# A change to a kernel

A Trainium2 kernel in Tile. Each change is traced through the code before it is run; then its result is given, and at the end why.

## The inputs

From the reference program:

~~~python
D_MODEL = 1024
BATCH = 1
SEQ = 512
DEPTH = 2
GRID_W = 64
CTX_LEN = 256
EPS = 1e-6
F_GROUPS = 4
F_GROUP_DIM = D_MODEL // 16
F_WIDTH = F_GROUPS * F_GROUP_DIM
M_HEADS = 4
M_HEAD_DIM = 3 * D_MODEL // 32
M_WIDTH = M_HEADS * M_HEAD_DIM
M_CHUNK = 64
K_CONV = 5
A_HEADS = 4
A_NOPE = 64
A_ROPE = 32
A_V = 3 * D_MODEL // 32
A_WIDTH = A_HEADS * A_V
Q_LORA = D_MODEL // 4
KV_LORA = D_MODEL // 8
Q_BLOCK = 128
ROPE_THETA = 10000.0
MLP_HIDDEN = 4 * D_MODEL
IN_WIDTHS = (F_WIDTH, M_WIDTH, M_WIDTH, M_WIDTH, M_WIDTH, 4 * M_HEADS, Q_LORA, KV_LORA, A_ROPE)
IN_WIDTH = F_WIDTH + 4 * M_WIDTH + 4 * M_HEADS + Q_LORA + KV_LORA + A_ROPE
MIX_WIDTH = F_WIDTH + M_WIDTH + A_WIDTH
HEAD_DIM = 64
A_Q_HEADS = 8
A_KV_HEADS = 2
B_GROUPS = ((128, 1), (512, 4), (2048, 16))
B_HEADS = 4
N_B = len(B_GROUPS)
D_FF = 4 * D_MODEL
A_Q_W = A_Q_HEADS * HEAD_DIM
A_KV_W = A_KV_HEADS * HEAD_DIM
B_W = B_HEADS * HEAD_DIM
IN_W = sum(IN_SIZES)
_drawn_inputs = setup_inputs
def setup_inputs(seed=0):
    out = dict(first_inputs(seed))
    for name, value in second_inputs(seed + 1).items():
        if name != "x":
            out[name + "_2"] = value
    return out
def setup_inputs(seed=0):
    import zlib
    import numpy as np
    out = dict(_drawn_inputs(seed))
    spreads = {}
    factors = {'g_norm1': 8.0,
     'g_norm2': 4.667,
     'g_mlstm': 8.0,
     'g_q_norm': 8.0,
     'g_kv_norm': 8.0,
     'g_final': 3.007,
     'g_mix_2': 4.308,
     'q_norm_a_2': 8.0,
     'k_norm_a_2': 8.0,
     'q_norm_b_2': 8.0,
     'k_norm_b_2': 8.0}
    for name, (base, spread) in spreads.items():
        noise = np.random.default_rng([zlib.crc32(name.encode()), seed]).standard_normal(out[name].shape)
        drawn = base * np.exp(spread * noise) if base else spread * noise
        out[name] = __import__('jax').numpy.asarray(drawn.astype(out[name].dtype))
    for name, factor in factors.items():
        out[name] = (out[name] * factor).astype(out[name].dtype)
    return out
~~~

## The kernel

This version passes the check below. Parts that the changes do not touch are left out, as marked.

~~~python
from contextlib import ExitStack
import numpy as np
import concourse.bacc as bacc
import concourse.bass as bass
import concourse.tile as tile
from concourse import mybir
from concourse.bass_utils import run_bass_kernel_spmd
F32 = mybir.dt.float32
F32R = mybir.dt.float32r
BF16 = mybir.dt.bfloat16
AF = mybir.ActivationFunctionType
ALU = mybir.AluOpType
AX = mybir.AxisListType
EPS = 1e-6
NEG = -1e30
DEPTH = 2
ROW, COL = 32, 64
SWAP8 = [i ^ 8 for i in range(32)]
SWAP16 = [i ^ 16 for i in range(32)]
HALVES = (slice(0, 256), slice(256, 512))
NORM = -0.5 / 1024
class Cols:
    def __init__(self):
        self.parts, self.at, self.n = [], {}, 0
    def add(self, name, a):
        a = np.asarray(a)
        assert a.shape[0] == 128 and a.ndim == 2, (name, a.shape)
        self.at[name] = (self.n, a.shape[1])
        self.parts.append(a)
        self.n += a.shape[1]
    def array(self):
        return np.ascontiguousarray(np.concatenate(self.parts, axis=1))
def feature_cols(v):
    return np.asarray(v).reshape(-1, 128).T
def units(w):
    k, m = w.shape
    return np.ascontiguousarray(w.reshape(k // 128, 128, m // 128, 128).transpose(2, 1, 0, 3))
def drain(g):
    for _ in g:
        pass
def by_classes(t):
    return t.rearrange("p (r u) -> p r u", r=4)
def cut(t, H, classes):
    return by_classes(t)[:, :, H.start // 4:H.stop // 4] if classes else t[:, H]
def weave(a, b, na, nb):
    credit = 0.0
    for _ in a:
        credit += nb / na
        while credit >= 1:
            credit -= 1
            if next(b, None) is None:
                credit = -1e9
        yield True
    for _ in b:
        yield True
class Stream:
    def __init__(self, name, n, v, x, t):
        self.name, self.n, self.v, self.x, self.t = name, n, v, x, t
        self.sums, self.wsums, self.h, self.r = {}, {}, [], {}
class Kernel:
    def __init__(self, nc, tc, st, d, at):
        self.nc, self.tc, self.d, self.at = nc, tc, d, at
        pool = lambda name, bufs, **k: st.enter_context(tc.tile_pool(name=name, bufs=bufs, **k))
        self.const = pool("const", 1)
        self.xp = pool("xp", 1)
        self.wp = pool("wp", 2)
        self.main = pool("main", 1)
        self.bank, self.rotate, self.early = "pm", False, []
        self.pending = []
        self.bg, self.rounds_done, self.pace, self.credit = iter(()), 0, 0, 0
        self.ps = pool("ps", 2, space=bass.MemoryType.PSUM)
        self.dram = pool("dram", 1, space=bass.MemoryType.DRAM)
        self.n_split = self.n_project = 0
    def col(self, name, i=0, n=1, rows=slice(0, 128)):
        o, m = self.at[name]
        assert i + n <= m
        return self.cols[rows, o + i:o + i + n]
    def psum(self, tag, shape):
        return self.ps.tile(shape, F32, tag=tag, name=tag, bufs=2)
    def new(self, tag, shape, name, dt=F32):
        if tag in MAIN:
            return self.main.tile(list(shape), dt, tag=tag, name=name, bufs=MAIN[tag])
        return self.pool.tile(list(shape), dt, tag=tag, name=name, bufs=self.bufs[tag])
    def split(self, hi, lo, src, eng=None):
        nc = self.nc
        nc.scalar.copy(out=hi, in_=src)
        (eng or nc.vector).tensor_tensor(out=lo, in0=src, in1=hi.bitcast(F32), op=ALU.subtract)
    def weights(self, src, nk, nm=128, dve=False, extra=None):
        nc = self.nc
        raw = self.wp.tile([128, nk, nm], F32, tag="raw", name="raw", bufs=3)
        nc.sync.dma_start(out=raw.rearrange("p (a k) m -> p a k m", a=src.shape[1]) if len(src.shape) == 4 else raw, in_=src)
        if extra:
            hi, lo = (self.new(extra, [128, nk, nm], "w3", F32R) for _ in range(2))
        else:
            hi = self.wp.tile([128, nk, nm], F32R, tag="whi", name="whi", bufs=2)
            lo = self.wp.tile([128, nk, nm], F32R, tag="wlo", name="wlo", bufs=2)
        self.split(hi, lo, raw, nc.vector if dve else nc.gpsimd)
        return hi, lo
    def mm3(self, out, w, xs, ks=None, wide=False):
        nc = self.nc
        hi, lo = w
        n, wide = len(xs), wide or out.shape[-1] > 256
        for i, (xh, xl) in enumerate(xs):
            k = ks[i] if ks else i
            nc.tensor.matmul(out, hi[:, k], xh, start=i == 0, stop=False)
            nc.tensor.matmul(out, hi[:, k], xl, start=False, stop=False)
            if wide:
                nc.tensor.matmul(out, lo[:, k], xh, start=False, stop=i == n - 1)
        if not wide:
            for i, (xh, xl) in enumerate(xs):
                nc.tensor.matmul(out, lo[:, ks[i] if ks else i], xh, start=False, stop=i == n - 1)
    def rsqrt(self, out, mean_ps, scale, tmp, eps=EPS, sq=None):
        nc = self.nc
        p = mean_ps.shape[0]
        nc.scalar.activation(out=tmp, in_=mean_ps, func=AF.Ln, scale=scale, bias=(self.eps if eps == EPS else self.eps2)[:p])
        nc.scalar.activation(out=tmp, in_=tmp, func=AF.Exp, scale=-0.5)
        sq = out if sq is None else sq
        nc.scalar.activation(out=sq, in_=tmp, func=AF.Square)
        nc.vector.scalar_tensor_tensor(out=mean_ps, in0=mean_ps, scalar=eps / scale, in1=sq, op0=ALU.add, op1=ALU.mult)
        nc.vector.scalar_tensor_tensor(out=out, in0=mean_ps, scalar=-3.0 / scale, in1=tmp, op0=ALU.add, op1=ALU.mult)
    def sigmoid(self, out, x, t=None):
        nc = self.nc
        nc.scalar.activation(out=out, in_=x, func=AF.Abs)
        if t is not None:
            nc.vector.tensor_scalar(out=t, in0=x, scalar1=0.0, scalar2=None, op0=ALU.min)
        nc.scalar.activation(out=out, in_=out, func=AF.Exp, scale=-1.0)
# ... lines 127 to 133 left out
    def load_consts(self):
        nc, d = self.nc, self.d
        c = self.const
        self.cols = c.tile([128, d["cols"].shape[1]], F32, name="cols")
        nc.sync.dma_start(out=self.cols, in_=d["cols"])
        self.ident = c.tile([128, 128], F32, name="ident")
        nc.sync.dma_start(out=self.ident, in_=d["ident"])
        self.eps = c.tile([128, 1], F32, name="eps")
        nc.vector.memset(self.eps, EPS)
        self.eps2 = c.tile([128, 1], F32, name="eps2")
        nc.vector.memset(self.eps2, EPS * EPS)
        self.tiny = c.tile([128, 1], F32, name="tiny")
        nc.vector.memset(self.tiny, 1e-19)
        self.ones = c.tile([128, 128], F32, name="ones")
        nc.vector.memset(self.ones, 1.0)
    def silu_c(self):
# ... lines 150 to 152 left out
        self.svec = s = t.tile([128, 24], F32, name="svec")
# ... lines 154 to 156 left out
        self.hot = t.tile([128, 2, 32], F32, name="hot")
# ... lines 158 to 162 left out
    def new_mod(self, name, nv):
        return self.const.tile([128, nv, 48], F32, name=name)
    def mod_cols(self, mod, ps, bias, at, nb, nv):
        nc = self.nc
        sb = self.new("t", [128, 128 * nb], "gsb")
        nc.scalar.copy(out=sb, in_=ps)
        pt = self.psum("pt", [128, nb, 128])
        for b in range(nb):
            nc.tensor.transpose(pt[:, b], sb[:, 128 * b:128 * b + 128], self.ident)
        cols = pt.rearrange("p b (q e) -> p q b e", e=32)
        bia = self.col(bias, at, 4 * nb).rearrange("p (q b) -> p q b", b=nb)
        for v in range(nv):
            nc.vector.tensor_tensor(out=mod[:, v, at:at + 4 * nb].rearrange("p (q b) -> p q b", b=nb),
                                    in0=cols[:, :, :, v], in1=bia, op=ALU.add)
    def gemv_now(self, r, src, out, tag, start, stop):
        nc = self.nc
        for k in range(8):
# ... lines 180 to 183 left out
            else:
                g = []
                for e in range(2):
                    t = self.wp.tile([128, 512], F32, tag=("g", "ga")[e], name="g", bufs=2)
# ... lines 188 to 192 left out
            yield True
    def gemvs_now(self, mod, rounds, src, bias):
        ps = self.psum("p2", [128, 4, 256])
        for i, r in enumerate(rounds):
            yield from self.gemv_now(r, src, ps[:, i], None, i % 2 == 0, i % 2 == 1)
            if i % 2:
                for j in (i - 1, i):
                    self.mod_cols(mod, ps[:, j], bias, 8 * rounds[j], 2, 2)
    def gemv_later(self, mod, r, src, bias, vs):
        nc = self.nc
        for hf in range(2):
            sums = self.psum("p2", [128, 2, 512])
            for k in range(8):
                g = self.wp.tile([128, 512], F32, tag="g", name="g", bufs=2)
                nc.sync.dma_start(out=g, in_=src[r, k][:, 512 * hf:512 * hf + 512])
                for j, v in enumerate(vs):
                    a = sums[:, j]
                    sk = self.svec[:, 8 * v + k:8 * v + k + 1]
                    if k == 0:
# ... lines 212 to 215 left out
            acc = [self.wp.tile([128, 512], F32, tag="ga", name="ga", bufs=2) for _ in vs]
            for j, a in enumerate(acc):
                nc.scalar.copy(out=a, in_=sums[:, j])
            ps = self.psum("pt", [128, 128])
            for q in range(4):
                for j, a in enumerate(acc):
                    nc.tensor.matmul(ps[32 * q:32 * q + 32], self.hot[:, j], a[:, 128 * q:128 * q + 128],
                                     start=j == 0, stop=j == len(acc) - 1, tile_position=(0, 32 * q))
            self.mod_cols(mod, ps, bias, 8 * r + 4 * hf, 1, len(vs))
        self.rounds_done += 1
    def later(self, rounds):
        for a in rounds:
            yield from self.gemv_later(*a)
    def tick(self):
        self.credit += self.pace
        while self.credit >= 1:
            self.credit -= 1
            next(self.bg, None)
    def until(self, n):
        while self.rounds_done < n:
            next(self.bg)
    def gain(self, name, g, sc):
        a = self.const.tile([128, 8], F32, name=name)
        self.nc.vector.scalar_tensor_tensor(out=a, in0=sc, scalar=1.0, in1=g, op0=ALU.add, op1=ALU.mult)
        self.nc.vector.tensor_scalar(out=a, in0=a, scalar1=NORM, scalar2=None, op0=ALU.mult)
        return a
    def times(self, name, g, c):
        t = self.const.tile([128, g.shape[-1]], F32, name=name)
        self.nc.vector.tensor_scalar(out=t, in0=g, scalar1=c, scalar2=None, op0=ALU.mult)
        return t
    def norm_tag(self, s, H):
        if H.stop - H.start == s.n:
            return s.t
        return next((t for t in ("nt", "of") if t in self.bufs), s.t)
    def norm_add(self, s, k, w=None, H=None):
        nc = self.nc
        H = H or slice(0, s.n)
        n = H.stop - H.start
        sums = s.sums if w is None else s.wsums
        if k == 0 and H.start == 0:
            sums["all"] = self.new("m", [128, s.n], "acc")
        sq = self.new(self.norm_tag(s, H), [128, n], "sq")
        acc, x = sums["all"][:, H], s.x[k][:, H]
        if w is None:
            nc.scalar.activation(out=sq, in_=x, func=AF.Square)
        else:
            nc.vector.scalar_tensor_tensor(out=sq, in0=x, scalar=w[:, k:k + 1], in1=x, op0=ALU.mult, op1=ALU.mult)
        if k == 0:
            sums[k, H.start] = sq
        elif k == 1:
            nc.vector.tensor_tensor(out=acc, in0=sums.pop((0, H.start)), in1=sq, op=ALU.add)
        else:
            nc.vector.tensor_tensor(out=acc, in0=acc, in1=sq, op=ALU.add)
    def norm_r(self, s, weighted=False, H=None):
        nc = self.nc
        H = H or slice(0, s.n)
        n = H.stop - H.start
        ps = self.psum("pt", [128, n])
        sums = s.wsums if weighted else s.sums
        nc.tensor.matmul(ps, self.ones, sums["all"][:, H], start=True, stop=True)
        t = self.new(self.norm_tag(s, H), [128, n], "v")
        if H.start == 0:
            s.r[weighted] = self.new("m", [128, s.n], "r")
        r = s.r[weighted]
        self.rsqrt(r[:, H], ps, 1.0 / 1024, t, EPS * EPS if weighted else EPS)
        return r
    def scaled(self, out, x, a, r, classes):
        if classes:
            out = by_classes(out)
            x, r = (t.rearrange("p (u r) -> p r u", r=4) for t in (x, r))
        self.nc.vector.scalar_tensor_tensor(out=out, in0=x, scalar=a, in1=r, op0=ALU.mult, op1=ALU.mult)
    def h_tile(self, s, k):
        if s.n == 512:
            t = self.new("h", [128, 2, 512], "h", F32R)
        elif "hc" in self.bufs:
            t = self.new("hc", [128, 2, 256], "h", F32R)
        else:
            t = self.new("W", [128, 2, 256], "h", F32R)
        return t[:, 0], t[:, 1]
    def norm_mod(self, s, a, sh, r=None, classes=False):
        r = self.norm_r(s) if r is None else r
        s.h = []
        for k in range(8):
            s.h.append(self.h_tile(s, k))
            self.mod_block(s, k, a, sh, r, slice(0, s.n), classes)
            yield True
    def mod_block(self, s, k, a, sh, r, H, classes=False):
        nc = self.nc
        y = self.new(s.t, [128, H.stop - H.start], "y")
        self.scaled(y, s.x[k][:, H], a[:, k:k + 1], r[:, H], classes)
        hi, lo = (cut(t, H, classes) for t in s.h[k])
        if classes:
            y = by_classes(y)
        nc.scalar.activation(out=hi, in_=y, func=AF.Identity, bias=sh[:, k:k + 1])
        nc.vector.scalar_tensor_tensor(out=lo, in0=y, scalar=sh[:, k:k + 1], in1=hi.bitcast(F32), op0=ALU.add, op1=ALU.subtract)
    def norm_halves(self, *args, **k):
        drain(self.norm_steps(*args, **k))
    def norm_steps(self, s, a, sh, weighted=False, classes=False):
        s.h = [self.h_tile(s, k) for k in range(8)]
        for H in HALVES:
            for k in range(8):
                if k == SKEW and H.start == 0:
                    self.norm_r(s, weighted, HALVES[1])
                self.mod_block(s, k, a, sh, s.r[weighted], H, classes)
                yield True
    def skewed(self, ws, xs, classes=False):
        for j, H in enumerate(HALVES):
            part = [(cut(h, H, classes), cut(l, H, classes)) for h, l in xs]
            for i, w in enumerate(ws):
                t = j * len(ws) + i
                if t == 2:
                    two = self.psum("p2", [128, 2, 512])
                ps = two[:, t % 2, 0:256] if t in (2, 3) else self.psum("pt" if t == 5 else "pm", [128, 256])
                self.mm3(ps, w, part, wide=WIDE)
                yield i, H, ps
    def head(self, src, xs, extra, classes=False):
        return self.skewed([self.weights(src[i], 8, extra=None if i else extra) for i in range(SKEWED)], xs, classes)
    def tail(self, s, src, xs, ga, norm, hook, extra):
        m0 = 8 - SKEWED
        for i, H, ps in self.skewed([self.weights(src[m], 8, extra=extra if m == 7 else None) for m in range(m0, 8)], xs):
            self.residual(s, m0 + i, ps, ga, H)
            norm(s, m0 + i, H=H)
            if m0 + i == 7 and H.start == 0:
                hook()
    def project(self, src, xs, n, nk=8):
        self.n_project += 1
        if self.early:
            w = self.early.pop(0)
        else:
            w = self.weights(src, nk, dve=self.dve_split(), extra="w3" if self.rotate and self.n_project % 3 == 0 else None)
        ps = self.psum(self.bank, [128, n])
        self.mm3(ps, w, xs)
        self.flush()
        self.tick()
        return ps
    def flush(self):
        while self.pending:
            self.pending.pop(0)()
    def dve_split(self):
        self.n_split += 1
        return self.split_every and self.n_split % self.split_every == 0
    def residual(self, s, m, ps, ga, H=slice(None), classes=False):
        nc, x = self.nc, s.x[m][:, H]
        if classes:
            t = self.new("t", [128, 512], "xc")
            nc.vector.scalar_tensor_tensor(out=by_classes(t), in0=by_classes(ps),
                                           scalar=ga[:, m:m + 1], in1=x.rearrange("p (u r) -> p r u", r=4), op0=ALU.mult, op1=ALU.add)
            nc.scalar.copy(out=x, in_=t)
        else:
            nc.vector.scalar_tensor_tensor(out=x, in0=ps, scalar=ga[:, m:m + 1], in1=x, op0=ALU.mult, op1=ALU.add)
    def mlp(self, ss, up, down, gas, norm=None, aside=None, head=False, hook=None, classes=False):
        norm = norm or self.norm_add
        lead = 0 if len(ss) == 1 else LEAD
        for c in range(4):
            hid = [[] for _ in ss]
            for i in range(8):
                if head and c == 0 and i < SKEWED:
                    if i == 0:
                        s, = ss
                        hid[0] += [self.hid_tile(s) for _ in range(SKEWED)]
                        for e, H, ps in self.head(up, s.h, "w3", classes):
                            self.relu2(s, ps, [cut(t, H, classes) for t in hid[0][e]])
                    continue
                if c == 0 and i < lead:
                    if i == 0:
                        ws = [self.weights(up[e], 8) for e in range(lead)]
                        for s, hs in zip(ss, hid):
                            for w in ws:
                                self.up(s, w, hs)
                    continue
                w = self.weights(up[8 * c + i], 8, dve=self.dve_split())
                for s, hs in zip(ss, hid):
                    self.up(s, w, hs)
                self.tick()
            last = c == 3
            for turn in reversed(list(zip(ss, hid, gas))) if last else (None,):
                for m in range(8 - SKEWED if hook and last else 8):
                    w = self.weights(down[8 * c + m], 8, dve=self.dve_split())
                    for s, hs, ga in (turn,) if last else zip(ss, hid, gas):
                        ps = self.psum("pm", [128, s.n])
                        self.mm3(ps, w, hs)
                        self.residual(s, m, ps, ga, classes=classes and c == 0)
                        if last:
                            norm(s, m)
                    self.tick()
                    if aside and last and s is ss[0]:
                        next(aside)
        if hook:
            self.tail(s, down[24:32], hs, ga, norm, hook, "w3")
    def up(self, s, w, hs):
        ps = self.psum("pm", [128, s.n])
        self.mm3(ps, w, s.h)
        hs.append(self.hid_tile(s))
        self.relu2(s, ps, hs[-1])
    def hid_tile(self, s):
        if s.n == 512:
            return [self.new("W", [128, s.n], "hid", F32R) for _ in range(2)]
        two = self.new("Wc", [128, 2, s.n], "hid", F32R)
        return two[:, 0], two[:, 1]
    def relu2(self, s, ps, out):
        nc, n = self.nc, ps.shape[-1]
        hi, lo = out
        r = self.new(s.t, [128, n], "relu")
        nc.scalar.activation(out=r, in_=ps, func=AF.Relu)
        q = self.new(s.t, [128, n], "relu2")
        nc.scalar.activation(out=q, in_=r, func=AF.Square)
        if len(hi.shape) == 3:
            r, q = by_classes(r), by_classes(q)
        nc.scalar.activation(out=hi, in_=r, func=AF.Square)
        nc.vector.tensor_tensor(out=lo, in0=q, in1=hi.bitcast(F32), op=ALU.subtract)
    def load_consts1(self, pool):
        nc, d = self.nc, self.d
        def get(name, dt=F32):
            t = pool.tile(list(d[name].shape), dt, name=name)
            nc.sync.dma_start(out=t, in_=d[name])
            return t
# ... lines 432 to 439 left out
        self.sel2 = pool.tile([128, 64], F32R, name="sel2")
# ... lines 441 to 444 left out
        for ps in ps_list:
# ... lines 446 to 451 left out
        pm = self.psum("pt", [128, n])
        for i, sq in enumerate(sqs):
# ... lines 454 to 457 left out
        for raw, g in zip(raws, gains):
# ... lines 459 to 464 left out
    def latents(self, s, l, full, ctx, o):
        nc, d, n, hs = self.nc, self.d, s.n, s.h
        src = d["w1_in"][l]
        keep = ctx is None
        nk = n if keep else n + 256
        R = slice(64, 96)
        ps = self.project(src[0], hs, n)
        G = self.new("r3", [16, nk], "G")
# ... lines 473 to 481 left out
        ps = self.project(src[1], hs, n)
# ... lines 483 to 489 left out
        if full:
# ... lines 491 to 493 left out
            gq = self.const.tile([128, 2], F32, name=f"gq{l}{s.name}")
# ... lines 495 to 498 left out
    def first_projections(self, s, l, full, ctx, o):
# ... lines 500 to 509 left out
        VA = []
        (lh, ll), = lat
        wh, wl = (w[:, 0, 256:640] for w in wkv)
        for b in range(nb):
            ps = self.psum("pm", [128, 384])
            B = slice(128 * b, 128 * b + 128)
# ... lines 516 to 523 left out
        if keep:
            s.kept = {"G": self.dram.tile([16, n], F32, name=f"kG{l}"), "kA": self.dram.tile([4, 96, n], F32, name=f"kkA{l}"),
                      "VA": self.dram.tile([nb, 128, 384], F32, name=f"kVA{l}"), "VM": self.dram.tile([nb, 128, 384], F32, name=f"kVM{l}")}
# ... lines 527 to 557 left out
    def rope(self, out, ps, cos, sin, swap, n, rows):
        nc = self.nc
        sh = self.new("t", [128, n], "rope_s")
        nc.vector.stream_shuffle(sh[rows], ps, swap)
        nc.vector.tensor_tensor(out=out, in0=ps, in1=cos, op=ALU.mult)
        nc.gpsimd.tensor_tensor(out=sh[rows], in0=sh[rows], in1=sin, op=ALU.mult)
        nc.vector.tensor_tensor(out=out, in0=out, in1=sh[rows], op=ALU.add)
# ... lines 565 to 579 left out
    def token_major(self, s, pieces, outs):
        nc, n = self.nc, s.n
        t = self.new(s.t, [128, n], "vt")
        for H, ps in pieces:
            nc.scalar.copy(out=t[:, H], in_=ps)
        def rest():
            pt = self.psum("pt", [128, n // 128, 128])
            for b in range(n // 128):
                nc.tensor.transpose(pt[:, b], t[:, 128 * b:128 * b + 128], self.ident)
            for b in range(n // 128):
                nc.vector.tensor_copy(out=outs[b], in_=pt[:, b])
        self.pending.append(rest)
    def conv_projections(self, s, l, full, o):
        n = s.n
        o["qk"] = qk = self.dram.tile([768, n], F32, name=f"qk{l}{s.name}")
        for b in range(6) if full else range(3, 6):
            ps = self.project(self.d["w1_in"][l][4 + b], s.h, n)
            self.conv_silu(s, l, b, ps, qk[128 * b:128 * b + 128])
            yield True
    def value_projections(self, s, l, ctx, o):
        nc, n = self.nc, s.n
        VM = [self.new("V", [128, 384], "VM") for _ in range(n // 128)]
# ... lines 602 to 616 left out
    def out_gates(self, s, l, o):
        nc, n, hs = self.nc, s.n, s.h
        o["so"] = []
        for j in range(3):
            ps = self.project(self.d["w1_in"][l][15 + j], hs, n)
            g = self.new("m" if s.name == "x" else "so", [128, n], "mo")
            self.sigmoid(g, ps, self.new(s.t, [128, n], "mo_t"))
            o["so"].append(g)
            yield True
    def put_y(self, s, ys, i, src, tokens=slice(None)):
        if s.name == "c":
            self.nc.sync.dma_start(out=s.y[i][:, tokens], in_=src)
        else:
            if ys[i] is None:
                t = self.new("h", [128, 2, s.n], "y2", F32R)
                ys[i] = t[:, 0], t[:, 1]
            self.split(ys[i][0][:, tokens], ys[i][1][:, tokens], src)
    def fourier(self, s, l, ys):
# ... lines 635 to 648 left out
        V = []
# ... lines 650 to 661 left out
        ps = self.psum("pm", [1, 2, 128])
# ... lines 663 to 666 left out
        for i in range(2):
            pa, pb = self.psum("pm", [128, 512]), self.psum("pm", [128, 512])
            A, B = pa[:, 0:half + 1], pb[:, 0:half - 1]
# ... lines 670 to 682 left out
    def mla(self, s, o, ya):
# ... lines 684 to 688 left out
        for half in range(n // 256):
            PT = {}
            for h in range(4):
                P = []
                for b in range(2):
                    Q = slice(256 * half + 128 * b, 256 * half + 128 * b + 128)
# ... lines 695 to 720 left out
            H = slice(256 * half, 256 * half + 256)
# ... lines 722 to 724 left out
    def softmax(self, ps, nk):
        nc = self.nc
        nm = self.new("c1", [128, 1], "nm")
        nc.vector.tensor_reduce(out=nm, in_=ps, axis=AX.X, op=ALU.max, negate=True)
        P = self.new("r3", [128, nk], "P")
        z = self.new("c1", [128, 1], "z")
        nc.scalar.activation(out=P, in_=ps, func=AF.Exp, bias=nm, accum_out=z)
        rz = self.new("c1", [128, 1], "rz")
        nc.vector.reciprocal(out=rz, in_=z)
        nc.vector.tensor_scalar(out=P, in0=P, scalar1=rz, scalar2=None, op0=ALU.mult)
        return P
    def gate_rows(self, s, l, G):
# ... lines 737 to 757 left out
        for dr in range(2):
            P = slice(32 * dr, 32 * dr + 32)
            im = ic = 0.0
            for a, e in segs:
                S = slice(a, e) if dr == 0 else slice(e - 1, a - 1 if a else None, -1)
# ... lines 763 to 784 left out
    def mlstm(self, s, l, o, ctx, rows_cc, ys):
# ... lines 786 to 803 left out
        acc, late = {}, iter(())
        def seen(Q, p, dr, kk):
            return slice(0, 256) if p != Q or kk == dr else slice(128 * kk, 128 * kk + 128)
        def scores(Q, p, dirs, W):
            cQ = slice(256 * Q, 256 * Q + 256)
            for h in range(4):
# ... lines 810 to 813 left out
                for dr in dirs:
                    rp = self.psum("pt", [128, 2, 256])
                    D = self.new("ta", [128, 2, 256], "D")
                    w = self.new("W", [128, 2, 256], "W")
                    for kk in range(2):
# ... lines 819 to 823 left out
                        T = seen(Q, p, dr, kk)
# ... lines 825 to 831 left out
        def values(Q, p, dirs, W, ends):
            for j in (3, 0, 1, 2):
                for dr in dirs:
                    if (Q, dr) not in acc:
                        acc[Q, dr] = self.psum("p2", [128, 4, 256])
                    for i, kk in enumerate((dr, 1 - dr)):
                        T = seen(Q, p, dr, kk)
# ... lines 839 to 844 left out
        for Q in range(nq):
# ... lines 846 to 849 left out
            for p in order:
                dirs = [dr for dr in range(2) if p in sets[dr]]
                W = {}
# ... lines 853 to 857 left out
    def chain(self, *steps):
        for x in steps:
            yield from x
    def mlstm_out(self, s, l, o, Q, acc, negm, ys):
        nc = self.nc
        cQ = slice(256 * Q, 256 * Q + 256)
        H = {}
# ... lines 865 to 876 left out
        H0, sq = H[0], H[1]
# ... lines 878 to 889 left out
    def mixers1(self, s, l, ctx, tail=iter(()), o=None, out=None):
        o, ya, ys = {} if o is None else o, [], [None] * 8
        drain(self.latents(s, l, True, ctx, o))
        def projections():
            if "qk" not in o:
                yield from self.conv_projections(s, l, True, o)
            yield from self.value_projections(s, l, ctx, o)
            yield from self.out_gates(s, l, o)
            if s.name == "x":
                yield from self.fourier(s, l, ys)
        steps = (3 if "qk" in o else 9) + 3 + (5 if s.name == "x" else 0)
        fill = projections()
        for _ in range(SPACER):
            next(fill)
        rc = self.gate_rows(s, l, o["G"])
        drain(self.first_projections(s, l, True, ctx, o))
        rec = self.mlstm(s, l, o, ctx, rc, ys)
        def rest():
            if s.name == "c":
                yield from self.fourier(s, l, ys)
            for j in range(3):
                self.put_y(s, ys, 5 + j, ya[j])
                yield True
            if out:
                o["out"] = out(ys)
                for _ in range(8 - HELD):
                    next(o["out"])
                    yield True
        if s.name == "x":
            both = self.chain(self.mla(s, o, ya), (next(rec) for _ in range(WITH[0])))
            drain(weave(fill, both, steps - SPACER, 10 + WITH[0]))
            drain(weave(rest(), rec, WITH[1], 27 - WITH[0]))
        else:
            first = weave(fill, self.mla(s, o, ya), steps - SPACER, 5)
            drain(weave(first, tail, steps - SPACER, AHEAD))
            for _ in self.bg:
                pass
            drain(weave(weave(rest(), rec, 8, 10), tail, 10, 14 - AHEAD))
        self.bank = "pm"
        return ys
    def keys1(self, s, l):
        o = {}
        yield from self.latents(s, l, False, None, o)
        yield from self.conv_projections(s, l, False, o)
        yield from self.first_projections(s, l, False, None, o)
        yield from self.value_projections(s, l, None, o)
    def out1(self, s, l, ys, ga, k0, k1, H=None):
        H = H or slice(0, s.n)
        xs = [(ys[k][0][:, H], ys[k][1][:, H]) for k in (0, 1, 5, 6, 7, 2, 3, 4)[k0:k1]]
        nk = k1 - k0
        some = 8 // nk
        for i in range(8):
            if i % some == 0:
                w = self.weights(self.d["w1_out"][l][i:i + some, :, k0:k1].rearrange("a p k m -> p a k m"), some * nk, dve=self.dve_split())
            ps = self.psum(self.bank, [128, H.stop - H.start])
            self.mm3(ps, w, xs, range(i % some * nk, i % some * nk + nk), wide=True)
            self.residual(s, i, ps, ga, H)
            if k1 == 8:
                self.norm_add(s, i, H=H)
            self.tick()
            yield True
    def read_y(self, s):
        ys = []
        for i in range(8):
            t = self.new("t", [128, s.n], "yc")
            self.nc.sync.dma_start(out=t, in_=s.y[i])
            two = self.new("W", [128, 2, s.n], "yc", F32R)
            self.split(two[:, 0], two[:, 1], t)
            ys.append((two[:, 0], two[:, 1]))
        return ys
    def load_consts2(self, pool):
        nc, d = self.nc, self.d
        def get(name, dt=F32):
            t = pool.tile(list(d[name].shape), dt, name=name)
            nc.sync.dma_start(out=t, in_=d[name])
            return t
        self.rope2 = get("rope2")
        self.dmask = get("dmask", BF16)
        self.bd64 = pool.tile([128, 128], F32R, name="bd64r")
        t = self.new("t", [128, 128], "bd64")
        nc.sync.dma_start(out=t, in_=d["bd64"])
        nc.vector.tensor_copy(out=self.bd64, in_=t)
    def head_block(self, pieces, l, kind, tab):
        nc = self.nc
        raw = self.new("t", [128, 512], "hraw")
# ... lines 975 to 977 left out
        for H, ps in pieces:
# ... lines 979 to 997 left out
    def head_gains(self):
        nc = self.nc
        self.hg = self.const.tile([128, 32], F32, name="hg")
        nc.vector.tensor_scalar(out=self.hg, in0=self.col("hgain", 0, 32), scalar1=-0.5 / 64, scalar2=None, op0=ALU.mult)
        q = self.hg.rearrange("p (l t g) -> p l t g", l=2, g=4)[:, :, :, 0:2]
        nc.vector.tensor_scalar(out=q, in0=q, scalar1=0.125, scalar2=None, op0=ALU.mult)
    def gqa(self, q, k, V, outs):
        nc = self.nc
        for u in range(4):
            t = self.new("of", [128, 512], "oa")
            for half in range(2):
                P = []
                for b in range(2):
                    Q = slice(256 * half + 128 * b, 256 * half + 128 * b + 128)
                    ps = self.psum("p2", [128, 2, 512])
                    for e in range(2):
                        E = slice(64 * e, 64 * e + 64)
# ... lines 1015 to 1027 left out
                PT = []
# ... lines 1029 to 1045 left out
    def dilated(self, u, q, k, V, outs):
        nc = self.nc
        t = self.new("of", [128, 512], "ob")
        for half in range(2):
            PT = []
            for e in range(2):
                E = slice(64 * e, 64 * e + 64)
                P = []
                for b in range(2):
                    r = 2 * half + b
                    Q = slice(128 * r, 128 * r + 128)
# ... lines 1057 to 1088 left out
            for g in (1, 2):
                for b in range(2):
                    B = slice(128 * b, 128 * b + 128)
                    for e in range(2):
                        nc.tensor.matmul(acc[64 * e:64 * e + 64, B], V(1 + 2 * g + u, 2 * half + b)[:, 64 * e:64 * e + 64],
                                         PT[3 * e + 2][:, g - 1, B], start=False, stop=g == 2 and b == 1, tile_position=(0, 64 * e))
            nc.scalar.copy(out=t[:, 256 * half:256 * half + 256], in_=acc)
            yield True
        outs.append(t)
    def mixers2(self, s, l, ga, hook, aside):
        nc, d, hs = self.nc, self.d, s.h
        src = d["w2_in"][l]
        all_ = lambda ps: [(slice(0, 512), ps)]
        proj = lambda i: self.project(src[i], hs, 512)
        vt = [self.new("V", [128, 3, 128], "V2") for _ in range(10)]
        V = lambda i, b: vt[(4 * i + b) // 3][:, (4 * i + b) % 3]
        put = lambda i, ps: self.token_major(s, ps, [V(i, b) for b in range(4)])
        some = [[] for _ in range(SKEWED)]
        for e, H, ps in self.head(src, hs, "P"):
            some[e].append((H, ps))
        ka = self.head_block(some[0], l, 1, 0)
        put(0, some[1])
        qa = [self.head_block(some[2 + i] if 2 + i < SKEWED else all_(proj(2 + i)), l, 0, 0) for i in range(4)]
        qb, kb, of = {}, {}, []
        def dil_proj(u):
            for g in range(3):
                kb[g, u] = self.head_block(all_(proj(6 + 6 * g + u)), l, 3 + 2 * g, 1)
                yield True
                qb[g, u] = self.head_block(all_(proj(8 + 6 * g + u)), l, 2 + 2 * g, 1)
                yield True
                put(1 + 2 * g + u, all_(proj(10 + 6 * g + u)))
                if g == 2:
                    self.flush()
                yield True
# ... lines 1123 to 1125 left out
        def gate(i):
            for b in range(2):
                ps = proj(24 + 8 * b + i)
                g = self.new("m", [128, 512], "gs")
                self.sigmoid(g, ps, self.new("t", [128, 512], "gt"))
                gates[i, b] = g
                yield True
        def gates_ahead():
            yield from gate(0)
            yield from gate(1)
# ... lines 1136 to 1140 left out
            self.split(hi, lo, t)
            os.append((hi, lo))
        mixed = []
        for i in range(8):
            if i + 2 < 8:
                drain(gate(i + 2))
            w = self.weights(d["w2_br"][l][i], 6)
            ga_, gb = gates[i, 0], gates[i, 1]
            pa = self.psum("pt", [128, 512])
            self.mm3(pa, w, os[0:4], [0, 1, 2, 3])
            nc.vector.tensor_tensor(out=ga_, in0=pa, in1=ga_, op=ALU.mult)
            pb = self.psum("pt", [128, 512])
            self.mm3(pb, w, os[4:6], [4, 5])
            nc.vector.tensor_tensor(out=gb, in0=pb, in1=gb, op=ALU.mult)
# ... lines 1155 to 1161 left out
            self.residual(s, i, ps, ga)
            self.norm_add(s, i)
        self.tail(s, d["w2_out"][l], mixed, ga, self.norm_add, hook, "P")
MAIN = {"h": 8, "W": 16, "t": 6, "m": 6}
BUFS_C = {"tc": 8, "ta": 3, "dv": 1, "hk": 5, "hq": 5, "V": 6, "r3": 5, "cu": 2, "ya": 4, "cc": 1, "H": 2, "c1": 12, "w3": 2, "so": 3}
BUFS_X = {"ta": 3, "hk": 4, "hq": 4, "V": 10, "r3": 4, "cu": 1, "ya": 3, "cc": 1, "H": 2, "c1": 8}
BUFS_M = {"hc": 8, "Wc": 8, "tc": 8, "r3": 1, "hk": 4, "V": 4, "cu": 2, "ct": 8}
BUFS_MLP = {"w3": 2, "nt": 8}
BUFS_B = {"qk": 12, "of": 6, "V": 10, "P": 3, "c1": 12}
def context(K, pool, bufs):
    K.pool, K.bufs = pool, bufs
    ct = [K.new("ct" if "ct" in bufs else ("hk", "hq")[k % 2], [128, 256], f"ct{k}") for k in range(8)]
    for k in range(8):
        K.nc.sync.dma_start(out=ct[k], in_=K.d["ctx"][k])
    return Stream("c", 256, 1, ct, "tc")
def build(nc, tc, d, at, out):
    with ExitStack() as st:
        K = Kernel(nc, tc, st, d, at)
        K.split_every = 0
# ... lines 1181 to 1189 left out
        X = Stream("x", 512, 0, [K.xp.tile([128, 512], F32, name=f"x{k}") for k in range(8)], "t")
        ydram = K.dram.tile([8, 128, 256], F32, name="ydram")
        C = None
        with tc.tile_pool(name="const1", bufs=1) as c1:
            with tc.tile_pool(name="ctx", bufs=1) as pool:
                ps = [K.psum("pt", [128, 256]) for _ in range(2)]
                first = K.chain(*(K.gemv_now(r, d["w1_mod"][0], ps[r], "h", True, True) for r in range(2)))
                for _ in range(START[0]):
                    next(first)
                C = context(K, pool, BUFS_C)
# ... lines 1200 to 1203 left out
                for i in range(START[0], 16):
                    if i == START[1]:
                        K.early = [K.weights(d["w1_in"][0][j], 8) for j in range(START[2])]
                    next(first)
                    if i % 8 == 7:
                        K.mod_cols(mod1[0], ps[i // 8], "bmod0", 8 * (i // 8), 2, 2)
                def load_x():
                    for k in range(8):
                        nc.sync.dma_start(out=X.x[k], in_=d["x"][k])
                        K.norm_add(X, k)
                        yield True
# ... lines 1215 to 1220 left out
                def ahead():
                    yield from K.norm_mod(X, K.gain("a10x", K.col("g10", 0, 8), mod(mod1, 0, 0, 1)), mod(mod1, 0, 0, 0))
                    yield from K.conv_projections(X, 0, True, o)
# ... lines 1224 to 1229 left out
            for l in range(2):
                with tc.tile_pool(name=f"x{l}", bufs=1) as pool:
                    K.pool, K.bufs = pool, BUFS_X
                    K.pace = PACE[1] if l == 0 else PACE[2]
                    def out_fa(ys):
                        K.until(0 if l == 0 else 6)
                        yield from K.out1(X, l, ys, mod(mod1, l, 0, 2), 0, 5)
                    o = o if l == 0 else {}
                    ys = K.mixers1(X, l, kept, o=o, out=out_fa)
                    drain(o["out"])
                    yc = K.read_y(C) if l == 0 else None
                    for H in HALVES:
                        drain(K.out1(X, l, ys, mod(mod1, l, 0, 2), 5, 8, H))
                        if H.start == 0:
                            K.norm_r(X, H=H)
                a = K.gain(f"a2{l}x", K.col(f"g2{l}", 0, 8), mod(mod1, l, 0, 4))
                with tc.tile_pool(name=f"m{l}", bufs=1) as pool:
                    ss = [X]
                    K.pool, K.bufs = pool, BUFS_MLP if l else BUFS_M
                    if l == 0:
                        C = context(K, pool, BUFS_M)
                    steps = K.norm_steps(X, a, mod(mod1, l, 0, 3), classes=l == 1)
                    if l:
                        drain(steps)
# ... lines 1254 to 1261 left out
                        def next_c():
                            K.until(2)
                            a = K.gain("a11c", K.col("g11", 0, 8), mod(mod1, 1, 1, 1))
                            drain(K.norm_mod(C, a, mod(mod1, 1, 1, 0)))
                            yield True
                            yield True
                            yield from K.keys1(C, 1)
# ... lines 1269 to 1275 left out
                    else:
                        wf = K.const.tile([128, 8], F32, name="wf")
                        gf = K.col("gfin", 0, 8)
                        nc.vector.tensor_tensor(out=wf, in0=gf, in1=gf, op=ALU.mult)
                        nc.vector.tensor_scalar(out=wf, in0=wf, scalar1=EPS, scalar2=None, op0=ALU.add)
                        weighted = lambda s, k, H=None: K.norm_add(s, k, wf, H)
                        def hook():
                            K.until(8)
                            K.pace = 0
                            K.norm_r(X, True, HALVES[0])
                        K.mlp(ss, d["w1_up"][l], d["w1_down"][l], gas, weighted, head=True, hook=hook, classes=True)
                        a = K.gain("b10", K.col("gmix0", 0, 8), mod(mod2, 0, 0, 1))
                        nc.vector.tensor_tensor(out=a, in0=a, in1=gf, op=ALU.mult)
                        K.norm_halves(X, a, mod(mod2, 0, 0, 0), True)
                        def finish():
                            for k in range(8):
                                K.norm_add(X, k)
                                yield True
                            r = K.norm_r(X)
                            gr = K.times("gr", gf, NORM)
                            for k in range(8):
                                K.scaled(X.x[k], X.x[k], gr[:, k:k + 1], r, False)
                                yield True
        with tc.tile_pool(name="const2", bufs=1) as c2:
            K.load_consts2(c2)
            hook = lambda: K.norm_r(X, H=HALVES[0])
            for l in range(2):
              with ExitStack() as blk:
                with tc.tile_pool(name=f"b{l}", bufs=1) as pool:
# ... lines 1305 to 1311 left out
                pool = K.pool = blk.enter_context(tc.tile_pool(name=f"mb{l}", bufs=1))
                K.bufs = BUFS_MLP
                a = K.gain(f"b2{l}", K.col(f"gmlp{l}", 0, 8), mod(mod2, l, 0, 4))
                K.norm_halves(X, a, mod(mod2, l, 0, 3))
                write = lambda s, k: nc.sync.dma_start(out=out[k], in_=s.x[k])
                K.mlp([X], d["w2_up"][l], d["w2_down"][l], [mod(mod2, l, 0, 5)], write if l else None, head=True, hook=None if l else hook)
                if l == 0:
                    K.until(18)
                    a = K.gain("b11", K.col("gmix1", 0, 8), mod(mod2, 1, 0, 1))
                    K.norm_halves(X, a, mod(mod2, 1, 0, 0))
SKEW = 3
SKEWED = 3
HELD = 2
START = (2, 14, 2)
AHEAD = 14
WITH = (6, 8)
LEAD = 1
WIDE = False
PACE = (2.0, 0, 0, 1.6, 1.6, 0, 1.6)
BANK = "pm"
SPACER = 1
def shape_constants():
# ... lines 1334 to 1372 left out
    for g in range(2):
        G = slice(64 * g, 64 * g + 64)
# ... lines 1375 to 1404 left out
def packed(v):
    return v.reshape(v.shape[:-1] + (4, 3, 32)).swapaxes(-3, -2).reshape(v.shape)
def pack_inputs(i):
# ... lines 1408 to 1414 left out
    for l in range(DEPTH):
# ... lines 1416 to 1431 left out
        for g, perm in gains:
            g = g[order] if perm else g
            hg += [np.tile(g, 2), np.tile(g[np.arange(64) ^ 16], 2)]
# ... lines 1435 to 1471 left out
def kernel(**inputs):
    arrays, at = pack_inputs({k: np.asarray(v) for k, v in inputs.items()})
    arrays.update(shape_constants())
    nc = bacc.Bacc("TRN2", target_bir_lowering=False, num_devices=1, dynamic_dma_scratch_size=1024)
    d = {k: nc.dram_tensor("in_" + k, list(a.shape), mybir.dt.from_np(a.dtype), kind="ExternalInput").ap() for k, a in arrays.items()}
    out = nc.dram_tensor("out_0", [8, 128, 512], F32, kind="ExternalOutput").ap()
    with tile.TileContext(nc) as tc:
        build(nc, tc, d, at, out)
    r = run_bass_kernel_spmd(nc, [{"in_" + k: a for k, a in arrays.items()}], core_ids=[0])
    y = np.asarray(r.results[0]["out_0"]).reshape(1024, 4, 128)
    return np.ascontiguousarray(y.transpose(2, 1, 0)).reshape(1, 512, 1024)
~~~

## The check

Each version is built for the chip and then run in the instruction-level simulator with its race detector on. The run must end, and the outputs must be finite and agree with the reference within bounds. A version can fail by a data race, a semaphore race, a deadlock, NaN or inf, wrong values, a read of memory that it has not written, or a refusal by the build. The simulator fills memory that was never written with NaN and refuses most reads of bytes that still belong to an earlier tile. Tile gives a tile its slot at its first write; tiles of one tag take their slots in the order in which the code first writes them, while other ready work may be reordered; a deadlock over slots is found when the kernel is built.

## Change 1, to the kernel above

~~~diff
--- before.py
+++ after.py
@@ -66,6 +66,7 @@
         self.wp = pool("wp", 2)
         self.main = pool("main", 1)
         self.bank, self.rotate, self.early = "pm", False, []
+        self.sums_in_psum = False
         self.pending = []
         self.bg, self.rounds_done, self.pace, self.credit = iter(()), 0, 0, 0
         self.ps = pool("ps", 2, space=bass.MemoryType.PSUM)
@@ -254,13 +255,21 @@
         sums = s.sums if w is None else s.wsums
         if k == 0 and H.start == 0:
             sums["all"] = self.new("m", [128, s.n], "acc")
-        sq = self.new(self.norm_tag(s, H), [128, n], "sq")
+            sums["ps"] = self.psum("pt", [128, s.n]) if self.sums_in_psum else None
         acc, x = sums["all"][:, H], s.x[k][:, H]
+        ps = sums["ps"]
+        if ps is not None and k == 0:
+            sq = ps[:, H]
+        else:
+            sq = self.new(self.norm_tag(s, H), [128, n], "sq")
         if w is None:
             nc.scalar.activation(out=sq, in_=x, func=AF.Square)
         else:
             nc.vector.scalar_tensor_tensor(out=sq, in0=x, scalar=w[:, k:k + 1], in1=x, op0=ALU.mult, op1=ALU.mult)
-        if k == 0:
+        if ps is not None:
+            if k:
+                nc.vector.tensor_tensor(out=acc if k == 7 else ps[:, H], in0=ps[:, H], in1=sq, op=ALU.add)
+        elif k == 0:
             sums[k, H.start] = sq
         elif k == 1:
             nc.vector.tensor_tensor(out=acc, in0=sums.pop((0, H.start)), in1=sq, op=ALU.add)
@@ -270,14 +279,19 @@
         nc = self.nc
         H = H or slice(0, s.n)
         n = H.stop - H.start
-        ps = self.psum("pt", [128, n])
+        whole = n == s.n
+        if H.start == 0:
+            s.rps = self.psum("pt", [128, s.n])
+            if whole:
+                s.r[weighted] = self.new("m", [128, s.n], "r")
+            else:
+                s.r[weighted] = s.rps
+        ps = s.rps[:, H]
         sums = s.wsums if weighted else s.sums
         nc.tensor.matmul(ps, self.ones, sums["all"][:, H], start=True, stop=True)
         t = self.new(self.norm_tag(s, H), [128, n], "v")
-        if H.start == 0:
-            s.r[weighted] = self.new("m", [128, s.n], "r")
         r = s.r[weighted]
-        self.rsqrt(r[:, H], ps, 1.0 / 1024, t, EPS * EPS if weighted else EPS)
+        self.rsqrt(r[:, H], ps, 1.0 / 1024, t, EPS * EPS if weighted else EPS, None if whole else self.new(self.norm_tag(s, H), [128, n], "v2"))
         return r
     def scaled(self, out, x, a, r, classes):
         if classes:
@@ -299,9 +313,10 @@
             s.h.append(self.h_tile(s, k))
             self.mod_block(s, k, a, sh, r, slice(0, s.n), classes)
             yield True
-    def mod_block(self, s, k, a, sh, r, H, classes=False):
-        nc = self.nc
-        y = self.new(s.t, [128, H.stop - H.start], "y")
+    def mod_block(self, s, k, a, sh, r, H, classes=False, y=None):
+        nc = self.nc
+        if y is None:
+            y = self.new(s.t, [128, H.stop - H.start], "y")
         self.scaled(y, s.x[k][:, H], a[:, k:k + 1], r[:, H], classes)
         hi, lo = (cut(t, H, classes) for t in s.h[k])
         if classes:
@@ -316,7 +331,9 @@
             for k in range(8):
                 if k == SKEW and H.start == 0:
                     self.norm_r(s, weighted, HALVES[1])
-                self.mod_block(s, k, a, sh, s.r[weighted], H, classes)
+                if k % 4 == 0:
+                    four = self.psum("p2", [128, 4, 256])
+                self.mod_block(s, k, a, sh, s.r[weighted], H, classes, four[:, k % 4])
                 yield True
     def skewed(self, ws, xs, classes=False):
         for j, H in enumerate(HALVES):
@@ -1141,6 +1158,7 @@
             self.split(hi, lo, t)
             os.append((hi, lo))
         mixed = []
+        self.sums_in_psum = True
         for i in range(8):
             if i + 2 < 8:
                 drain(gate(i + 2))
@@ -1162,6 +1180,7 @@
             self.residual(s, i, ps, ga)
             self.norm_add(s, i)
         self.tail(s, d["w2_out"][l], mixed, ga, self.norm_add, hook, "P")
+        self.sums_in_psum = False
 MAIN = {"h": 8, "W": 16, "t": 6, "m": 6}
 BUFS_C = {"tc": 8, "ta": 3, "dv": 1, "hk": 5, "hq": 5, "V": 6, "r3": 5, "cu": 2, "ya": 4, "cc": 1, "H": 2, "c1": 12, "w3": 2, "so": 3}
 BUFS_X = {"ta": 3, "hk": 4, "hq": 4, "V": 10, "r3": 4, "cu": 1, "ya": 3, "cc": 1, "H": 2, "c1": 8}
@@ -1238,10 +1257,12 @@
                     ys = K.mixers1(X, l, kept, o=o, out=out_fa)
                     drain(o["out"])
                     yc = K.read_y(C) if l == 0 else None
+                    K.sums_in_psum = True
                     for H in HALVES:
                         drain(K.out1(X, l, ys, mod(mod1, l, 0, 2), 5, 8, H))
                         if H.start == 0:
                             K.norm_r(X, H=H)
+                    K.sums_in_psum = False
                 a = K.gain(f"a2{l}x", K.col(f"g2{l}", 0, 8), mod(mod1, l, 0, 4))
                 with tc.tile_pool(name=f"m{l}", bufs=1) as pool:
                     ss = [X]
@@ -1283,7 +1304,9 @@
                             K.until(8)
                             K.pace = 0
                             K.norm_r(X, True, HALVES[0])
+                        K.sums_in_psum = True
                         K.mlp(ss, d["w1_up"][l], d["w1_down"][l], gas, weighted, head=True, hook=hook, classes=True)
+                        K.sums_in_psum = False
                         a = K.gain("b10", K.col("gmix0", 0, 8), mod(mod2, 0, 0, 1))
                         nc.vector.tensor_tensor(out=a, in0=a, in1=gf, op=ALU.mult)
                         K.norm_halves(X, a, mod(mod2, 0, 0, 0), True)
@@ -1314,7 +1337,9 @@
                 a = K.gain(f"b2{l}", K.col(f"gmlp{l}", 0, 8), mod(mod2, l, 0, 4))
                 K.norm_halves(X, a, mod(mod2, l, 0, 3))
                 write = lambda s, k: nc.sync.dma_start(out=out[k], in_=s.x[k])
+                K.sums_in_psum = not l
                 K.mlp([X], d["w2_up"][l], d["w2_down"][l], [mod(mod2, l, 0, 5)], write if l else None, head=True, hook=None if l else hook)
+                K.sums_in_psum = False
                 if l == 0:
                     K.until(18)
                     a = K.gain("b11", K.col("gmix1", 0, 8), mod(mod2, 1, 0, 1))
~~~

### Trace

1. Hunks in order.
- `__init__`: adds the flag `sums_in_psum`, False.
- `norm_add`: under the flag, takes a "pt" tile `sums["ps"]` of [128, s.n] F32, one bank for n=512. Block 0's squares go there and the later sums accumulate there; at k == 7 the result goes to `acc` in SBUF.
- `norm_r`: takes `s.rps`, one "pt" tile for both halves, at `H.start == 0`. For halves, `s.r[weighted]` is that PSUM tile, and a scratch tile "v2" is added.
- `mod_block` and `norm_steps`: `y` may be a quarter of a "p2" tile [128, 4, 256], which is two banks.
- `mixers2`: flag on before the `mixed` loop, off after `tail`.
- `build`, out1 halves: flag on around the two `HALVES` trips.
- `build`, first-block layer-1 mlp: flag on around it.
- `build`, second-block mlp: flag on when l is 0.

2. PSUM budget. `psum` gives every tag two buffers. "pm" takes 2 x 1 bank, "pt" takes 2 x 1, and "p2" takes 2 x 2 ([128, 2, 512] or [128, 4, 256], both 4 KiB per partition). That is 8 banks, the full number the Trainium skill's PSUM page gives. The change adds no tag and no larger shape, so space is unchanged. What changes is the lifetime of "pt" tiles, of which two can be live.

3. Are the operands legal? In `norm_add`, `in0=ps[:, H]` is PSUM and `in1=sq` is SBUF for k ≥ 1. In `rsqrt` the two vector instructions have `in0=mean_ps` in PSUM with `in1=sq` or `tmp` in SBUF; "v2" exists so that `sq` does not become `out`, which is now PSUM. In `scaled`, `x` is SBUF and `r` PSUM. In `mod_block` the low part reads `y` from PSUM and `hi` from SBUF. The PSUM page allows VectorE at most one tensor input from PSUM, and each instruction keeps to that. Writes are 4-byte F32, and no GpSimd instruction gets the new tiles.

4. Does in-place `rsqrt` destroy a value early? With `out` equal to `mean_ps`, `Ln` reads it into `tmp`, `Exp` updates `tmp`, `Square` writes v2, then the first vector instruction rewrites `mean_ps` and the second reads it and writes the same elements. The original already overwrote `mean_ps` at the fourth step. The values are unaltered.

5. Does the second half's matmul harm the first half's r? `norm_r(s, weighted, HALVES[1])` runs a `start=True` matmul on columns 256 to 511 of the bank holding r for columns 0 to 255. The PSUM page says the start clears bits, not data. Blocks 0 to 2 have read columns 0:256 by then, and blocks 3 to 7 read the kept data. Same-bank accesses of different engines are serialized by Tile. Values survive.

6. Is `sums["ps"]` always set? It is written as a key at k == 0 with H.start 0, before `ps = sums["ps"]`. For half 1 at k = 0 the key stays and `sq = ps[:, 256:512]`. With the flag off it is None, and the old branches run, `sums.pop((0, H.start))` included. No missing key.

7. The out1 path, slots of "pt". Half 0: `sums["ps"]` (slot A) is written at k=0. After k=7, `norm_r(X, H=H)` puts `s.rps` in slot B. Half 1: A is still needed for columns 256:512 and B for the later normalisation, so both slots are held for eight trips. Does anything there ask for a third? `out1` uses `self.bank`, set to "pm" at the end of `mixers1`. `self.tick()` could run `gemv_later`, which takes "pt", but the pace is `PACE[1]` or `PACE[2]`, both 0, and leftover credit stays below 1. Nothing asks, so half 1 finishes, A is released after k = 7, and this path holds up.

8. The `mixed` loop in `mixers2`: `pa` and `pb` are "pt" tiles, taken with the flag on. `pa` is read by its `tensor_tensor` before `pb` needs a slot, so one slot serves both in turn. Lines 1155 to 1161 are left out; the calls that end them are printed. No stop is shown here.

9. The `tail` path, which uses `skewed`. SKEWED is 3, so m0 = 5, three weights, two halves, t = 0 to 5:
- t=0, 1: "pm", blocks 5 and 6, half 0.
- t=2: "p2", block 7, half 0; then `if m0 + i == 7 and H.start == 0: hook()`.
- t=3: the same "p2" tile; t=4: "pm".
- t=5: `self.psum("pt" if t == 5 else "pm", [128, 256])`, block 7, half 1.

Can t=5 get its "pt" slot? Take the first flagged mlp, l=1 of the first block, norm `weighted`. In its last chunk `norm(s, 0)` with H covering all columns puts `sums["ps"]` in slot A. The hook after t=2 runs `K.until(8)`, then `K.norm_r(X, True, HALVES[0])`, which puts `s.rps` in slot B.

10. Following both releases. Slot A's last access is `norm_add` at k=7, half 1: `tensor_tensor(out=acc ..., in0=ps[:, H], in1=sq)`. Its `sq` reads `s.x[7][:, 256:512]`, which `residual` writes from the t=5 PSUM tile. So A is free only after t=5's matmuls. Slot B is read as `s.r[weighted]` in `norm_steps`, and it also receives the half-1 matmul on `sums["all"][:, 256:512]`, whose value comes from that same k=7 `norm_add`. So B too is free only after t=5. The t=5 tile's first write waits for A or B, and each waits for it: a cycle. The original broke it because its norm_r PSUM tile was free once `rsqrt` ended and the sums sat in "m".

11. Could reordering help? `rps` is first written before the t=5 tile in code order, and tiles of one tag keep that order. The dependencies through x[7] are data, so no order avoids the cycle. The same pattern recurs in the `mixers2` tail and the second block's l=0 mlp.

12. Remaining place: `norm_steps` takes "p2" tiles `four`, each read by its four `mod_block` calls before the second next one is needed; two slots rotate. The left-out callers around it do not bear on step 10.

13. Weighing: operand rules, aliasing and bank clears held in steps 3 to 6. The one fault is the three-way demand on two "pt" slots at t=5, certain on every schedule. The build is expected to find the slot deadlock.

Verdict before the run: it deadlocks (chance of passing: 4 in 100).

### Result

The version deadlocked.

~~~text
DeadlockException: Deadlock detected!
Tile g_20684 (needed by I-20685, InstDMACopy from kernel.py::208) is waiting for a slot of tag 'g' (without tag= or offset=, a tile's tag is its name) of pool 'wp' (bufs=2); all of that tag's slots are held by g_20639, g_20681.
Tile pt_16528 (needed by I-16529, InstMatmult from kernel.py::106) is waiting for a slot of tag 'pt' (without tag= or offset=, a tile's tag is its name) of pool 'ps' (bufs=2); all of that tag's slots are held by pt_16178, pt_16462.
Tile whi_16847 (needed by I-16849, InstTensorCopy from kernel.py::87) is waiting for a slot of tag 'whi' (without tag= or offset=, a tile's tag is its name) of pool 'wp' (bufs=2); all of that tag's slots are held by whi_16663, whi_16669.
Tile raw_16977 (needed by I-16978, InstDMACopy from kernel.py::92) is waiting for a slot of tag 'raw' (without tag= or offset=, a tile's tag is its name) of pool 'wp' (bufs=3); all of that tag's slots are held by raw_16655, raw_16845, raw_16923.
If the tiles on a line above must be live at the same time, raise bufs= for their tag or give some of them another tag.
  line 1503, in kernel: with tile.TileContext(nc) as tc:
~~~

## Trying a fix

Steps 9 and 10 found it. Tile pt_16528, first written at line 106 in mm3, matches the t == 5 request in skewed. Its holders pt_16178 and pt_16462 fit sums["ps"] and s.rps. The tail needs another tag there; "pm" frees t=1 without block 7.

~~~diff
--- before.py
+++ after.py
@@ -336,5 +336,5 @@
                 self.mod_block(s, k, a, sh, s.r[weighted], H, classes, four[:, k % 4])
                 yield True
-    def skewed(self, ws, xs, classes=False):
+    def skewed(self, ws, xs, classes=False, last="pt"):
         for j, H in enumerate(HALVES):
             part = [(cut(h, H, classes), cut(l, H, classes)) for h, l in xs]
@@ -343,5 +343,5 @@
                 if t == 2:
                     two = self.psum("p2", [128, 2, 512])
-                ps = two[:, t % 2, 0:256] if t in (2, 3) else self.psum("pt" if t == 5 else "pm", [128, 256])
+                ps = two[:, t % 2, 0:256] if t in (2, 3) else self.psum(last if t == 5 else "pm", [128, 256])
                 self.mm3(ps, w, part, wide=WIDE)
                 yield i, H, ps
@@ -350,5 +350,5 @@
     def tail(self, s, src, xs, ga, norm, hook, extra):
         m0 = 8 - SKEWED
-        for i, H, ps in self.skewed([self.weights(src[m], 8, extra=extra if m == 7 else None) for m in range(m0, 8)], xs):
+        for i, H, ps in self.skewed([self.weights(src[m], 8, extra=extra if m == 7 else None) for m in range(m0, 8)], xs, last="pm"):
             self.residual(s, m0 + i, ps, ga, H)
             norm(s, m0 + i, H=H)
~~~

In the tail, t=4 and t=5 reuse the "pm" slots of t=0 and t=1, whose residuals need neither long-lived "pt" tile. Block 7 then finishes and frees the sums. All three tails use this route, while the head keeps "pt", since mixers2 holds its pieces together. No bank is added. The remaining risk is a hidden second cycle around the new "p2" tiles or in left-out lines, or a PSUM fault that the deadlock masked. Chance of passing: 84 in 100.

The patched version passed the check.

The pass confirms that no slot cycle remains and that values agree in the simulator; the patched version was not run on a chip. Line 106 serves each `mm3` call, so the message alone does not show that `pt_16528` is the t == 5 request. The patch changes only the tag of that request in the tail, and its pass bears out that this request closed the cycle. The patch cures the fault and keeps the whole change. In the tails, t=5 now waits for a "pm" slot. No run tested a hunk alone.

## Why change 1 failed

A slot stays held until every access to its tile is done; that rule and the code's `bufs=2` for each PSUM tag decide the case. Before the change, the running sums sat in SBUF under "m", and r did too. The "pt" tile of `norm_r` was free once `rsqrt` ended, so both "pt" slots could be free for t=5 without waiting for block 7 of half 1. The waits on `whi`, `raw` and `g` are likely knock-on stalls.

On a chip. The build stops while the instructions are being ordered, so no program exists and nothing reaches a chip.

The trace in hindsight. The forecast was right, by the real cause: steps 9 and 10 decided it. Recounted: 2 + 2 + 4 = 8 banks, and t=5 is block 7 of half 1. Step 8 rested partly on left-out lines, and step 12 set aside left-out callers; the pass of the patched version bears both out for the check. Which of the three flagged uses of `tail` stopped first is not named by the message. The same pass agrees with steps 4, 5 and 7 in the simulator.

To carry over. When a change lengthens the life of PSUM tiles in a two-buffer tag, list every request for that tag between first write and last read, including odd cases such as `t == 5`, and check whether the holder's release depends on that request.
